# A change to a kernel

A Trainium2 kernel in raw Bass. Each change is traced through the code before it is run; then its result is given, and at the end why.

## The inputs

From the reference program:

~~~python
D_MODEL = 1024
BATCH = 1
SEQ = 512
DEPTH = 2
GRID_W = 64
CTX_LEN = 256
HEAD_DIM = 64
N_HEADS_TOTAL = D_MODEL // HEAD_DIM
A_HEADS = N_HEADS_TOTAL // 2
A_KV_HEADS = A_HEADS // 4
A_REP = A_HEADS // A_KV_HEADS
B_HEADS = N_HEADS_TOTAL // 4
C_HEADS = N_HEADS_TOTAL // 4
DIFF_DIM = HEAD_DIM // 2
WIN_H_MAX = 8
WIN_W = 16
Q_BLOCK = 128
FFN_DIM = ((8 * D_MODEL // 3 + 127) // 128) * 128
ROPE_THETA = 10000.0
EPS = 1e-6
IN_SIZES = (A_HEADS * HEAD_DIM, A_KV_HEADS * HEAD_DIM, A_KV_HEADS * HEAD_DIM,
            B_HEADS * HEAD_DIM, B_HEADS * HEAD_DIM, B_HEADS * HEAD_DIM,
            C_HEADS * HEAD_DIM, C_HEADS * HEAD_DIM, C_HEADS * HEAD_DIM)
IN_COLS = A_HEADS * HEAD_DIM + 2 * A_KV_HEADS * HEAD_DIM + 3 * B_HEADS * HEAD_DIM + 3 * C_HEADS * HEAD_DIM
CHUNK = 64
QBLOCK = 128
MIX_WIDTH = D_MODEL
CONV_WIDTH = MIX_WIDTH // 4
CONV_K = 3
ATT_WIDTH = (MIX_WIDTH - CONV_WIDTH) // 2
DSA_HEADS = ATT_WIDTH // HEAD_DIM
ROPE_DIM = HEAD_DIM // 4
def setup_inputs(seed=0):
    out = dict(first_inputs(seed))
    for name, value in second_inputs(seed + 1).items():
        if name != "x":
            out[name + "_2"] = value
    return out
def setup_inputs(seed=0):
    import zlib
    import numpy as np
    out = dict(_drawn_inputs(seed))
    spreads = {}
    factors = {'b_ada': 3.048,
     'g_norm1': 8.0,
     'gq_a': 8.0,
     'gk_a': 8.0,
     'gq_b': 8.0,
     'gk_b': 8.0,
     'rpb_b': 8.0,
     'gq_c': 8.0,
     'gk_c': 8.0,
     'lambda_q1': 8.0,
     'lambda_k1': 8.0,
     'lambda_q2': 8.0,
     'lambda_k2': 6.825,
     'g_subln': 21.672,
     'g_norm2': 8.0,
     'conv_b': 8.0,
     'rel_bias_2': 3.241}
    for name, (base, spread) in spreads.items():
        noise = np.random.default_rng([zlib.crc32(name.encode()), seed]).standard_normal(out[name].shape)
        drawn = base * np.exp(spread * noise) if base else spread * noise
        out[name] = __import__('jax').numpy.asarray(drawn.astype(out[name].dtype))
    for name, factor in factors.items():
        out[name] = (out[name] * factor).astype(out[name].dtype)
    return out
~~~

## The kernel

This version passes the check below. Parts that the changes do not touch are left out, as marked.

~~~python
import math
from contextlib import ExitStack
import numpy as np
import concourse.bass as bass
from concourse import mybir
F32 = mybir.dt.float32
F32R = mybir.dt.float32r
I32 = mybir.dt.int32
ALU = mybir.AluOpType
ACT = mybir.ActivationFunctionType
AX = mybir.AxisListType
P = 128
D = 1024
KT = D // P
SEQ = 512
CTX = 256
MEM = 256
DEPTH = 2
GRID_W = 64
# ... lines 20 to 23 left out
FT = FFN // P
# ... lines 25 to 33 left out
NRAW = 3
NSPLIT = 3
# ... lines 36 to 38 left out
    half = dim // 2
    inv = (10000.0 ** (-np.arange(0, half, 2, dtype=np.float32) / half)).astype(np.float32)
    t = np.arange(SEQ)
    row, col = (t // GRID_W).astype(np.float32), (t % GRID_W).astype(np.float32)
# ... lines 43 to 45 left out
def constant_arrays():
    i = np.arange(P)
    eye = (i[:, None] == i[None, :]).astype(np.float32)
    mean = np.full((P, P), 1.0 / D, np.float32)
    blk64 = (i[:, None] // 64 == i[None, :] // 64).astype(np.float32)
    blk32 = (i[:, None] // 32 == i[None, :] // 32).astype(np.float32)
    pair = np.zeros((P, P), np.float32)
    pair[i[::2] + 1, i[::2]] = -1.0
    pair[i[::2], i[::2] + 1] = 1.0
    half_d = np.zeros((P, P), np.float32)
    freq = np.zeros((P, 2), np.float32)
    half_i = np.zeros((P, P), np.float32)
    for mat, period, half, c in ((half_d, 64, 8, 0), (half_i, 32, 4, 1)):
# ... lines 59 to 64 left out
    q = np.arange(P) % 64
    start = np.clip(q - WIN_W // 2, 0, GRID_W - WIN_W)
    kc = np.arange(GRID_W)
# ... lines 68 to 74 stand in the diff
def param_columns():
# ... lines 76 to 83 left out
PCOL, NPARAM = param_columns()
NGRP = -(-NPARAM // P)
GAINS = ("gq_a", "gk_a", "gq_b", "gk_b", "gq_c", "gk_c", "g_subln")
# ... lines 87 to 115 left out
            add(("mix_in", l), "w_in_2", l, 0, KT, tile["pieces"])
# ... lines 117 to 124 left out
        for step in ffn_steps(GROUPS_2, 1):
# ... lines 126 to 132 left out
ADA_FIRST = 4
# ... lines 134 to 144 left out
TOKENS = {"x": SEQ, "c": CTX}
# ... lines 146 to 179 left out
    before = [m for m in range(j) if m % 2 == j % 2 and ("blk" in tiles[m] or is_value(tiles[m]))]
# ... lines 181 to 194 left out
INDEX_FIRST, CONV_STEP = 5, 17
# ... lines 196 to 203 left out
def build(nc, A, out, counts):
# ... lines 205 to 210 left out
    def mark(name, key, by=1):
        totals[name] = totals.get(name, 0) + by
        assert (name, key) not in marked, (name, key)
        marked.add((name, key))
        counts[name, key] = totals[name]
        return sems[name], by
    def at(name, key):
        if strict:
            return sems[name], counts[name, key]
        return sems[name], counts.get((name, key), 1)
    marked = set()
    strict = bool(counts)
    with ctx:
        def sb(name, shape, dt=F32, where=ctx):
            return where.enter_context(nc.sbuf_tensor(name, shape, dt))
        XT = sb("x_t", [P, KT, SEQ])
        CT = sb("ctx_t", [P, KT, CTX])
        HH = sb("h_hi", [P, KT, SEQ], F32R)
        HL = sb("h_lo", [P, KT, SEQ], F32R)
        RAW = sb("w_raw", [P, NRAW, KT, P])
        WH = sb("w_hi", [P, NSPLIT, KT, P], F32R)
        WL = sb("w_lo", [P, NSPLIT, KT, P], F32R)
# ... lines 233 to 239 stand in the diff
        SILU = sb("silu_c", [P, KT, 2])
        SILUS = sb("silu_split", [P, KT, 4], F32R)
        SEL = sb("sum_split", [4, 2])
        HG = sb("head_gain", [P, 2, len(GAINS)])
        LAM = sb("lam", [P, 2, 4])
        RELC = sb("rel_const", [P, 12])
# ... lines 246 to 252 left out
        IW = sb("idx_weights", [P, 4, 8])
# ... lines 254 to 269 stand in the diff
        def prm_range(name, i, n):
            c = PCOL[name][0] + i
            return PRM[:, :, :].rearrange("p g c -> p (g c)")[:, c:c + n]
        ph = ExitStack()
        XN = sb("x_nat", [P, 6, D], where=ph)
        PROWS = sb("param_rows", [P, NGRP, P], where=ph)
        RPBR, RELR = RSTD[0:120, 0:P], RSTD[0:12, P:SEQ]
        WA = sb("w_ada_first", [P, 4, KT, 4 * P], where=ph)
# ... lines 278 to 280 left out
        QK = sb("qk_t", [P, 13, SEQ + CTX], where=ph)
# ... lines 282 to 285 left out
        AROW = sb("ada_rows", [4, 4 * P], where=ph)
# ... lines 287 to 297 left out
        TBK = sb("rel_bias_t", [P, 6, 256], where=ph)
        DMASK = sb("sel_mask", [P, 4, SEQ], where=ph)
# ... lines 300 to 314 left out
        ph = ExitStack()
# ... lines 316 to 328 stand in the diff
                     "rot_done", "rope_step", "scores_done", "bias_step", "neg_max", "exp_done", "mix_step", "sum_recip", "recip_turned", "recip_copied",
# ... lines 330 to 351 left out
        def wide(slot):
# ... lines 353 to 363 stand in the diff
                            sp.dma_start(to, view).then_inc(*mark("rows_in", (name, a), 16))
                for i, name in enumerate(("lambda_q1", "lambda_k1", "lambda_q2", "lambda_k2")):
                    for l in range(DEPTH):
                        sp.dma_start(LAMV[:, l, i, :], A[name][l:l + 1, :].broadcast_to([P, 32])).then_inc(
# ... lines 368 to 376 stand in the diff
                        sp.wait_ge(*at("first_lo", 4 * ADA_FIRST - 1))
                    else:
                        sp.wait_ge(*at("h_hi", (("n1", "c", l), 0)))
                if n < 4:
                    sp.dma_start(ROPE[:, n, :], A["const_rope"][:, n, :]).then_inc(*mark("rope_in", (l, n), 16))
                    return
                if (l, n) == (0, 4):
                    sp.wait_ge(*at("pad_written", "rpb"))
                part, h = (n - 4) // B_HEADS, (n - 4) % B_HEADS
                row = (l * B_HEADS + h) * 15 + 1 - part
                sp.dma_start(TB[64 * part:64 * part + 64, h, :, :],
                             bass.AP(RPB_PAD.tensor, row * 64 * P + 63, [[P - 1, 64], [64 * P, 14], [1, 64]])).then_inc(
                                 *mark("tab_in", ("win", l) if n == 11 else (l, n), 16))
# ... lines 390 to 408 stand in the diff
                    src = pieces[0][2]
                    w = A[name][layer, :, src:src + P]
                    for half in range(2):
                        sp.dma_start(RAW[64 * half:64 * half + 64, c % NRAW, 0:4, :],
                                     w[256 * half:256 * half + 256, :].rearrange("(k p) n -> p k n", p=64)).then_inc(
# ... lines 414 to 417 left out
                if name == "w_ada":
                    src = pieces[0][2]
# ... lines 420 to 431 left out
        def tok(S):
            return TOK[:, RMS.index(S), 0:TOKENS[S[1]] // P]
        LN_MEAN, LN_VAR, LN_STD, LN_SHIFT = (TOK[:, len(RMS) + i, :] for i in range(4))
        def rms_bank(S):
# ... lines 436 to 443 stand in the diff
            return S[0] in ("ln2", "ln3") and k % 4 != 3
# ... lines 445 to 601 left out
        def _(pool):
# ... lines 603 to 607 left out
            for c, (name, _, _, nk, _) in enumerate(CHUNKS):
                if c in norms:
                    S = norms[c]
                    for k in range(KT):
                        if lo_on_pool(S, k):
                            pool.wait_ge(*at("h_hi", (S, k)))
                            nc.gpsimd.tensor_tensor(HL[:, k, :], XT[:, k, :], HH[:, k, :].bitcast(F32),
# ... lines 615 to 623 stand in the diff
            def stage_end():
# ... lines 625 to 635 left out
            def weights(c):
                w = (WH[:, c % NSPLIT], WL[:, c % NSPLIT])
                pe.wait_ge(*at("w_lo", c))
                return w
            def tile_t(c, out_ap, acts, T, nk=KT, normed=None):
                w = weights(c)
# ... lines 642 to 653 stand in the diff
                                             IDENT)
# ... lines 655 to 661 stand in the diff
                for t in range(column.shape[1]):
                    m = pe.matmul(PS[:, bank, t * P:(t + 1) * P], column[:, t:t + 1].broadcast_to([P, P]), IDENT, start=True,
                                  stop=True)
# ... lines 665 to 677 stand in the diff
                    pe.wait_ge(*at("v_copied" if is_value(tiles[p]) else "blk_std", (S, p)))
            def turn_values(S, j, T):
                for t in range(T // P):
                    m = pe.transpose(PS[:, 4 + j % 2, t * P:(t + 1) * P], SQ[j % 2][:, t * P:(t + 1) * P], IDENT)
                m.then_inc(*mark("v_turned", (S, j)))
            def ada_product(out_ap, hi, lo, j):
                for k in range(2):
                    for n, w in enumerate((hi, lo)):
                        m = pe.matmul(out_ap, SILUS[:, 2 * j + k, :], w[:, k, :], start=(j == 0 and k == 0 and n == 0),
                                      stop=(j == 3 and k == 1 and n == 1))
                return m
# ... lines 689 to 697 left out
            def ada_turn(rows, out):
                for n in range(4):
                    m = pe.matmul(out(n), rows[:, n * P:(n + 1) * P], SEL[:, :], start=True, stop=True)
                return m
# ... lines 702 to 858 left out
            def layer_norm(S, mem_tiles=None):
# ... lines 860 to 865 left out
                tok_sum(RSTD, 4, b + 3, 4).then_inc(*mark("stat_done", S))
# ... lines 867 to 870 left out
                pe.wait_ge(*at("tok_mean", S))
# ... lines 872 to 910 stand in the diff
                    attend(attention_plan_1(s, l))
                    stage_end()
                    out_proj(("out", s, l), IDS["out", s, l], TOKENS[s])
                    rms_stat(("n2", s, l))
# ... lines 915 to 921 stand in the diff
                        before_last=turn_mem if l == DEPTH - 1 else None)
                    if l + 1 < DEPTH:
                        rms_stat(("n1", s, l + 1))
# ... lines 925 to 930 stand in the diff
                            pe.wait_ge(*at("rope_step", (("mix_in", l), 2, "sum")))
                            pe.wait_ge(*at("v_copied", (("mix_in", l), 3)))
# ... lines 933 to 938 left out
                project(("mix_in", l), mixer_tiles(), IDS["mix_in", l], SEQ, {0: HALF_D, 2: HALF_I},
                        ("ln3", l - 1) if l else None, logits)
# ... lines 941 to 979 left out
        def _(act):
# ... lines 981 to 985 left out
            def split(c):
                nk = KT if CHUNKS[c][0] == "w_ada" else CHUNKS[c][3]
                act.wait_ge(*at(f"w_loaded{c % NRAW}", c))
                if c >= NSPLIT:
                    act.wait_ge(*at("w_used", c - NSPLIT))
                nc.scalar.activation(WH[:, c % NSPLIT, 0:nk, :], RAW[:, c % NRAW, 0:nk, :], ACT.Copy).then_inc(
                    *mark("w_hi", c))
# ... lines 993 to 1006 stand in the diff
                warmed.append(n)
                nc.scalar.activation(WARM[:, n:n + 1], EPSC[:, 0:1], ACT.Sqrt)
            def square(S, tile, k, ready):
                act.wait_ge(*ready)
                if k >= 4:
                    act.wait_ge(*at("sum_step", (S, max(k - 4, 1))))
                nc.scalar.activation(SQ4[k % 4][:, 0:tile.shape[1]], tile, ACT.Square).then_inc(*mark("sq_ready", (S, k)))
            def rms_std(S):
                act.wait_ge(*at("stat_done", S))
                nc.scalar.activation(tok(S), rms_sums(S), ACT.Sqrt, bias=EPSC[:, 0:1]).then_inc(
                    *mark("tok_std", S))
# ... lines 1018 to 1034 left out
                                act.wait_ge(*at("v_turned" if is_value(tiles[p]) else "blk_done", (S, p)))
# ... lines 1036 to 1196 left out
            def layer_norm(S, cs=None, evict=None):
# ... lines 1198 to 1205 left out
                for k in range(KT):
# ... lines 1207 to 1210 left out
                    nc.scalar.activation(XT[:, k, :], XT[:, k, :], ACT.Identity, bias=prm(name + "_b_2", S[1] * KT + k),
                                         scale=prm(name + "_g_2", S[1] * KT + k)).then_inc(*mark("x_ready", (S, k)))
                    if S != ("ln3", DEPTH - 1):
                        act.wait_ge(*at("x_ready", (S, k)))
                        nc.scalar.activation(HH[:, k, :], XT[:, k, :], ACT.Copy).then_inc(*mark("h_hi", (S, k)))
            act.dma_start(PACK[:, :], A["const_pack"]).then_inc(*mark("consts_in", "pack", 16))
            act.wait_ge(*at("zeroed", "prows"))
            pieces = [piece for name in FIRST_ROWS for piece in row_pieces(name)]
            for n, (a, to, view) in enumerate(pieces):
# ... lines 1220 to 1269 stand in the diff
                    out_proj(("out", s, l), IDS["out", s, l], TOKENS[s], XT if s == "x" else CT, rms=("n2", s, l))
# ... lines 1271 to 1281 left out
            for l in range(DEPTH):
                if l == 0:
                    act.dma_start(POSI[:, :], A["positions_2"][0:1, :].broadcast_to([P, SEQ])).then_inc(
                        *mark("tab_in", ("pos", l), 16))
# ... lines 1286 to 1293 stand in the diff
                        nc.scalar.activation(ROPE2[:, i, :], ROPE2[:, i, :], ACT.Sin).then_inc(*mark("trig_act", (l, i)))
# ... lines 1295 to 1306 left out
                project(("mix_in", l), mixer_tiles(), IDS["mix_in", l], SEQ, QK2, 0, beside)
# ... lines 1308 to 1348 left out
        def _(dve):
# ... lines 1350 to 1354 left out
            def own(name, key, ins):
                ins.then_inc(*mark(name, key))
                dve.wait_ge(*at(name, key))
            def lo(name, key, out_ap, full, hi):
                nc.vector.tensor_tensor(out_ap, full, hi.bitcast(F32), ALU.subtract).then_inc(*mark(name, key))
            def add_square(S, k, T, total):
                if k == 0:
                    return
                for m in ((0, 1) if k == 1 else (k,)):
                    dve.wait_ge(*at("sq_ready", (S, m)))
                own("sum_step", (S, "total" if k == KT - 1 else k), nc.vector.tensor_tensor(
                    total[:, 0:T], SQ4[0][:, 0:T] if k == 1 else total[:, 0:T], SQ4[k % 4][:, 0:T], ALU.add))
# ... lines 1367 to 1379 stand in the diff
                for k in range(KT + 1):
# ... lines 1381 to 1420 left out
                        own("rope_step", (S, j, "cos"), nc.vector.tensor_tensor(q, q, tables[:, t["rope"], 0:T], ALU.mult))
                        nc.vector.tensor_tensor(q, q, r, ALU.add).then_inc(*mark("rope_step", (S, j, "sum")))
# ... lines 1423 to 1455 left out
                own("sum_step", ((ln, "mean"), "total" if k == KT - 1 else k), nc.vector.tensor_tensor(
                    ACC[:, :], x[:, 0, :] if k == 1 else ACC[:, :], x[:, k, :], ALU.add))
                if k == KT - 1:
                    add_square((ln, "var"), k, T, RSTD)
            def out_proj(S, cs, T, x, gate, rms=None, ln=None):
                for n in range(KT):
                    residual(S, n, cs[n], PS[:, lin_bank(n), 0:T], n, T, x, gate(n), ALPHA)
                    beside_residual(S, n, n, T, x, rms, ln)
            def attend(att):
                S, steps, turns, groups, PTt = att["S"], att["steps"], att["turns"], att["groups"], att["PT"]
# ... lines 1466 to 1471 stand in the diff
                            ps = scores(att, i, lane)
# ... lines 1473 to 1483 left out
                                    own("bias_step", (S, i, lane, n), nc.vector.tensor_tensor_reduce(
                                        ps[:, a:b], ps[:, a:b], bias, 1.0, TAKEN, ALU.add, ALU.max, BMAX[:, c:c + 1]))
# ... lines 1486 to 1648 left out
            nc.vector.tensor_copy(PRM[:, 0, :], PS[:, 6, 0:P]).then_inc(*mark("param_step", "first_rows"))
            nc.vector.tensor_copy(PRM[:, PCOL["c"][0] // P, c0:c0 + 16], PS[:, 6, P + c0:P + c0 + 16]).then_inc(
                *mark("turned_taken", "first_rows"))
            dve.wait_ge(*at("consts_in", "pack"))
            own("param_step", "sel", nc.vector.tensor_tensor(SEL[:, :], IDENT[0:4, 0:2], IDENT[0:4, 2:4], ALU.add))
            def late_params():
# ... lines 1655 to 1663 stand in the diff
                for l in range(DEPTH):
                    v = LAMV[:, l, :, :].rearrange("p (a b) d -> p a b d", b=2)
                    own("param_step", ("lam_prod", l),
                        nc.vector.tensor_tensor(prod[:, l], v[:, :, 0, :], v[:, :, 1, :], ALU.mult))
                    nc.vector.tensor_reduce(LAM[:, l, 2:4], prod[:, l], AX.X, ALU.add).then_inc(
                        *mark("param_step", "lam_sum" if l else ("lam_sum", l)))
            def lam_ends():
                dve.wait_ge(*at("param_act", "lam_exp"))
                for l in range(DEPTH):
                    lam_init = 0.8 - 0.6 * math.exp(-0.3 * l)
                    own("param_step", ("lam_diff", l), nc.vector.tensor_tensor(LAM[:, l, 3:4], LAM[:, l, 1:2],
                                                                              LAM[:, l, 0:1], ALU.subtract))
                    own("param_step", ("neg_lam", l), nc.vector.tensor_scalar(LAM[:, l, 2:3], LAM[:, l, 3:4], -lam_init,
                                                                             None, ALU.add))
                    nc.vector.tensor_scalar(HG[:, l, 6:7], prm("gains", l * len(GAINS) + 6), 1.0 - lam_init, None,
                                            ALU.mult).then_inc(*mark("param_step", ("g_sub", l)))
# ... lines 1680 to 1683 left out
            def gain_mod(l, a, b):
                for w, name in enumerate(("g_norm1", "g_norm2")):
                    if not a <= 8 + 24 * w < b:
                        continue
                    for s in range(2):
# ... lines 1689 to 1716 stand in the diff
                                                    ALU.add).then_inc(*mark("bias_step", ("window", l, h)))
                        dve.wait_ge(*at("rope_in", (l, 3)))
# ... lines 1719 to 1723 left out
                for s in streams(l):
# ... lines 1725 to 1731 left out
                    out_proj(("out", s, l), IDS["out", s, l], TOKENS[s], CT if si else XT,
# ... lines 1733 to 1739 stand in the diff
                    norm(("n2", s, l), x, TOKENS[s], lambda k: GMOD[:, l, 1, si, k:k + 1],
                         lambda k: MOD[:, l, 24 + k, si:si + 1])
                    ffn(("ffn", s, l), IDS["ffn", s, l], TOKENS[s], l, GROUPS_1, 2, x,
                        lambda k: MOD[:, l, 40 + k, si:si + 1], rms=("n1", s, l + 1) if l + 1 < DEPTH else None,
                        first="x" if l == DEPTH - 1 else None, before_last=turn_mem if l == DEPTH - 1 else None)
                    stage_end()
            for l in range(DEPTH):
# ... lines 1747 to 1774 left out
                def beside(step):
# ... lines 1776 to 1781 left out
                    for n in index_logits(step):
# ... lines 1783 to 1792 left out
                        if h == 7:
                            last = DMASK[:, t, t * P:nk]
                            own("idx_step", (l, t, "causal"), nc.vector.tensor_tensor(last, last, CAUSAL, ALU.add))
                    if index_rounds(step) is not None:
# ... lines 1797 to 1800 left out
                            own("idx_step", (l, t, r, "out"), nc.vector.match_replace(sc, TOP8[:, :], sc, TAKEN))
# ... lines 1802 to 1814 stand in the diff
                    own("trig_step", (l, "float"), nc.vector.tensor_copy(TMP[0], POSI[:, :]))
                    angles((2, 3))
                project(("mix_in", l), mixer_tiles(), IDS["mix_in", l], SEQ, QK2, 0, ROPE2,
                        lambda t: DV[:, :, :] if t["kind"] == "dv" else VN2[:, :, t["col"]:t["col"] + P], beside)
# ... lines 1819 to 1864 left out
~~~

## The check

Each version is built for the chip and then run in the instruction-level simulator with its race detector on. The run must end, and the outputs must be finite and agree with the reference within bounds. A version can fail by a data race, a semaphore race, a deadlock, NaN or inf, wrong values, a read of memory that it has not written, or a refusal by the build. The simulator fills memory that was never written with NaN and refuses most reads of bytes that still belong to an earlier tile.

## Change 1, to the kernel above

~~~diff
--- before.py
+++ after.py
@@ -68,7 +68,8 @@
     inside = (kc[None, :] >= start[:, None]) & (kc[None, :] < start[:, None] + WIN_W)
     window = np.where(inside, 0.0, NEG).astype(np.float32)
     causal = np.where(i[None, :] // CHUNK <= i[:, None] // CHUNK, 0.0, NEG).astype(np.float32)
-    pack = np.concatenate([eye, mean, blk64, blk32, pair, half_d, half_i, causal, window, freq], axis=1)
+    head = np.tile(np.array([0.125, 1.0, 0.125, 1.0, 32.0 ** -0.5, 1.0], np.float32), (P, 1))
+    pack = np.concatenate([eye, eye[::-1], blk64, blk32, pair, half_d, half_i, causal, window, freq, head, mean[:, :1]], axis=1)
     ca, sa = axial_tables(64)
     cc, sc = axial_tables(32)
     return {"const_pack": pack, "const_rope": np.stack([ca, sa, cc, sc], axis=1)}
@@ -233,7 +234,7 @@
         ACC = sb("acc", [P, SEQ])
         RSTD = sb("rstd", [P, SEQ])
         WORK = sb("work", [P, 4 * 768])
-        PACK = sb("const_sb", [P, 8 * P + 64 + 2])
+        PACK = sb("const_sb", [P, 8 * P + 64 + 2 + 6 + 1])
         PRM = sb("params", [P, NGRP, P])
         MOD = sb("mod", [P, DEPTH, 48, 2])
         GMOD = sb("gain_mod", [P, DEPTH, 2, 2, KT])
@@ -254,16 +255,18 @@
         TOK = sb("tok_stats", [P, 11, 4])
         WARM = sb("table_warm", [P, 16])
         PS = ctx.enter_context(nc.psum_tensor("psum", [P, 8, 512], F32))
-        IDENT, MEAN, BLK64, BLK32, PAIR, HALF_D, HALF_I, CAUSAL = (PACK[:, i * P:(i + 1) * P] for i in range(8))
+        IDENT, FLIP, BLK64, BLK32, PAIR, HALF_D, HALF_I, CAUSAL = (PACK[:, i * P:(i + 1) * P] for i in range(8))
         WINDOW = PACK[:, 8 * P:8 * P + 64]
         FREQ = PACK[:, 8 * P + 64:8 * P + 66]
+        HEAD_SCALE = PACK[:, 8 * P + 66:8 * P + 72]
+        MEAN = PACK[:, 8 * P + 72:8 * P + 73]
         BLK = (BLK64, BLK32)
         SQ = [WORK[:, 512 * i:512 * i + 512] for i in range(2)]
         TMP = [WORK[:, 1024 + 512 * i:1536 + 512 * i] for i in range(2)]
         SQ4 = SQ + TMP
         MEMN = WORK[:, 0:2 * D].rearrange("p (i c) -> p i c", i=2)
         PROBS = {width: [WORK[:, width * i:width * (i + 1)] for i in range(4 * 768 // width)] for width in (512, 768)}
-        TMP_ROWS = [WORK[0:4, 512 * b:512 * b + 512] for b in range(ADA_FIRST)]
+        FIRST_ROW = WORK[0:4, 2048 + 3 * P:2048 + 7 * P]
         def prm(name, i):
             c = PCOL[name][0] + i
             return PRM[:, c // P, c % P:c % P + 1]
@@ -316,13 +319,13 @@
         OUTS = sb("out_nat", [P, 4, D], where=ph)
         ph.close()
         RPB_PAD = nc.dram_tensor("rpb_pad", (120, 64, P), F32).ap()
-        REL_PAD = nc.dram_tensor("rel_pad", (12, P, 384), F32).ap()
+        REL_PAD = nc.dram_tensor("rel_pad", (12, 384), F32).ap()
         for i in range(NRAW):
             sem(f"w_loaded{i}")
         for i in range(4):
             sem(f"ada_in{i}")
         for name in ("w_hi", "w_lo", "w_used", "stage_end", "consts_in", "lam_in", "rows_in", "first_rows_in", "x_in", "ctx_in", "mem_in",
-                     "bias_in", "rel_in", "rope_in", "tab_in", "bias2_in", "pad_written", "rel_written", "sq_summed", "zeroed", "x_ready", "ada_ready", "first_hi", "first_lo", "first_used", "ada_rows", "ada_turned", "ada_taken", "v_turned", "mem_hi_made", "mem_lo_made", "turned", "turned_taken", "param_step", "param_act",
+                     "bias_in", "rel_in", "rope_in", "tab_in", "bias2_in", "pad_written", "rel_written", "rel_flipped", "zeroed", "x_ready", "first_turned", "first_hi", "first_lo", "first_used", "ada_rows", "ada_turned", "ada_taken", "v_turned", "mem_hi_made", "mem_lo_made", "turned", "turned_taken", "param_step", "param_act",
                      "ada_done", "sq_ready", "sum_step", "stat_done", "tok_step", "tok_var", "tok_std", "tok_rstd", "tok_mean", "rstd_spread", "mean_spread",
                      "shift_done", "shifted", "norm_step", "norm_mid", "h_hi", "h_lo", "h_lo_pool",
                      "lin_done", "raw_copied", "raw_squared", "v_copied", "blk_done", "blk_std", "qk_step",
@@ -353,11 +356,21 @@
             return slot.rearrange("p k c -> p (k c)").rearrange("p (k n) -> p k n", n=4 * P)
         @block.sync
         def _(sp):
+            def gain_rows():
+                for l in range(DEPTH):
+                    for i, name in enumerate(GAINS):
+                        c = PCOL["gains"][0] + l * len(GAINS) + i
+                        w = A[name].shape[1]
+                        to = PROWS[c % P:c % P + 1, c // P, :].rearrange("p (r w) -> p r w", w=w)
+                        sp.dma_start(to, A[name][l:l + 1, :].unsqueeze(1).broadcast_to([1, P // w, w])).then_inc(
+                            *mark("rows_in", (name, l), 16))
             for i in range(4):
+                if i == 3:
+                    sp.wait_ge(*at("turned", "first_rows"))
+                    gain_rows()
                 w = A["w_ada"][0, :, i * 4 * P:(i + 1) * 4 * P].rearrange("(k p) n -> p k n", p=P)
                 sp.dma_start(WA[:, i, :, :], w).then_inc(*mark(f"ada_in{i}", "first", 16))
             def rest_of_rows():
-                sp.wait_ge(*at("turned", "first_rows"))
                 for name in PCOL:
                     if name not in FIRST_ROWS + ("gains",):
                         for a, to, view in row_pieces(name):
@@ -368,9 +381,7 @@
                             *mark("lam_in", "last" if (i, l) == (3, DEPTH - 1) else (name, l), 16))
                 sp.dma_start(RELC[:, :], bass.AP(A["rel_reversed"].tensor, 0, [[0, P], [REL_SIZE, 12]]),
                              allow_slow_non_contiguous=True).then_inc(*mark("rows_in", "rel_const", 16))
-                sp.wait_ge(*at("bias_in", "rpb"))
-                sp.dma_start(RPB_PAD, RPBR[:, :].unsqueeze(1).broadcast_to([120, 64, P])).then_inc(
-                    *mark("pad_written", "rpb", 16))
+            rest_of_rows()
             def table(l, n):
                 if n == 0:
                     if l == 0:
@@ -390,19 +401,15 @@
             tables = {IDS["qkv", "c", l][0] + TABLE_LAG + n: (l, n) for l in range(DEPTH) for n in range(12)}
             rel = IDS["ffn", "x", 0]
             for c, (name, layer, k0, nk, pieces) in enumerate(CHUNKS):
-                if c == NRAW:
-                    rest_of_rows()
                 if c - 1 in tables:
                     table(*tables[c - 1])
                 if c == rel[6]:
                     sp.wait_ge(*at("zeroed", "rows"))
                     sp.dma_start(RELR[:, 127:127 + REL_SIZE], A["rel_reversed"].rearrange("l h r -> (l h) r")).then_inc(
                         *mark("rel_in", "last", 16))
-                if c in rel[20:24]:
-                    n = 3 * (c - rel[20])
+                if c == rel[20]:
                     sp.wait_ge(*at("zeroed", "rel"))
-                    sp.dma_start(REL_PAD[n:n + 3], RELR[n:n + 3, :].unsqueeze(1).broadcast_to([3, P, 384])).then_inc(
-                        *mark("rel_written", "last" if n == 9 else n, 16))
+                    sp.dma_start(REL_PAD[:, :], RELR[:, :]).then_inc(*mark("rel_written", "last", 16))
                 if c >= NRAW:
                     sp.wait_ge(*at("w_lo", c - NRAW))
                 if name == "w_out":
@@ -436,8 +443,11 @@
             return 2 if S[0] == "n1" else 6
         def rms_sums(S):
             if S[0] == "n1" and S[2] == 0:
-                return PS[:, 0:TOKENS[S[1]] // P, 8 * int(S[1] == "c")]
+                return PS[:, int(S[1] == "c"), 0:TOKENS[S[1]] // P]
             return PS[:, rms_bank(S), 0:TOKENS[S[1]] // P]
+        FIRST_TURNS = (3, 3, 3, 3, 4, 5)
+        def first_squares(n):
+            return [(("n1", "xc"[m // KT], 0), m % KT) for m in (2 * n - 12, 2 * n - 11) if 0 <= m < 2 * KT]
         def ln_bank(S):
             return 0 if S[0] == "ln3" else 4
         def lo_on_pool(S, k):
@@ -615,9 +625,11 @@
                                                     ALU.subtract).then_inc(*mark("h_lo_pool", (S, k)))
                 nk = KT if name == "w_ada" else nk
                 pool.wait_ge(*at("w_hi", c))
-                nc.gpsimd.tensor_tensor(WL[:, c % NSPLIT, 0:nk, :], RAW[:, c % NRAW, 0:nk, :],
-                                        WH[:, c % NSPLIT, 0:nk, :].bitcast(F32), ALU.subtract).then_inc(
-                                            *mark("w_lo", c))
+                step = 2 if name in ("w_in", "w_in_2") else nk
+                for k in range(0, nk, step):
+                    m = nc.gpsimd.tensor_tensor(WL[:, c % NSPLIT, k:k + step, :], RAW[:, c % NRAW, k:k + step, :],
+                                                WH[:, c % NSPLIT, k:k + step, :].bitcast(F32), ALU.subtract)
+                m.then_inc(*mark("w_lo", c))
         @block.tensor
         def _(pe):
             stage = [0]
@@ -642,12 +654,12 @@
                 product(out_ap, lambda a, k: w[a][:, k, :], lambda b, k: acts[b][:, k, 0:T], nk, normed).then_inc(
                     *mark("w_used", c))
             H = (HH, HL)
-            def turn_in(S, n):
-                for i in range(n):
+            def turn_in(S, ns):
+                for i in ns:
                     for half in range(2):
-                        b = (2 * i + half) % 8
-                        if 2 * i + half >= 8:
-                            pe.wait_ge(*at("turned_taken", (S, 2 * i + half - 8)))
+                        b = (2 * i + half) % 4
+                        if 2 * i + half >= 4:
+                            pe.wait_ge(*at("turned_taken", (S, 2 * i + half - 4)))
                         rows = MEMN if S == "mem" else XN
                         for k in range(4):
                             m = pe.transpose(PS[:, b, k * P:(k + 1) * P], rows[:, i, (4 * half + k) * P:(4 * half + k + 1) * P],
@@ -655,7 +667,7 @@
                         m.then_inc(*mark("turned", (S, 2 * i + half)))
             def tok_sum(sums, n, bank, col):
                 for t in range(n):
-                    m = pe.matmul(PS[:, bank, col + t:col + t + 1], sums[:, t * P:(t + 1) * P], MEAN[:, 0:1], start=True,
+                    m = pe.matmul(PS[:, bank, col + t:col + t + 1], sums[:, t * P:(t + 1) * P], MEAN, start=True,
                                   stop=True)
                 return m
             def tok_rows(bank, column):
@@ -665,13 +677,17 @@
                 return m
             def rms_stat(S):
                 pe.wait_ge(*at("sum_step", (S, "total")))
-                tok_sum(ACC, TOKENS[S[1]] // P, rms_bank(S), 0).then_inc(*mark("stat_done", S))
+                bank = rms_bank(S)
+                if S[0] == "n1" and S[2] == 0:
+                    bank = int(S[1] == "c")
+                    pe.wait_ge(*at("turned_taken", ("in", 11)))
+                tok_sum(ACC, TOKENS[S[1]] // P, bank, 0).then_inc(*mark("stat_done", S))
             def spread(S):
                 pe.wait_ge(*at("tok_rstd", S))
                 tok_rows(7, tok(S)).then_inc(*mark("rstd_spread", S))
             def ln_shift(ln, S):
                 pe.wait_ge(*at("resid", (S, 0 if ln[0] != "ln3" else KT * (len(GROUPS_2) - 1))))
-                pe.matmul(PS[:, ln_bank(ln) + 2, :], MEAN, XT[:, 0, :], start=True, stop=True).then_inc(*mark("shift_done", ln))
+                pe.matmul(PS[:, ln_bank(ln) + 2, :], MEAN.broadcast_to([P, P]), XT[:, 0, :], start=True, stop=True).then_inc(*mark("shift_done", ln))
             def aux_bank_free(S, tiles, j):
                 p = aux_before(tiles, j)
                 if p is not None:
@@ -872,39 +888,40 @@
                 tok_rows(b + 1, LN_SHIFT).then_inc(*mark("mean_spread", S))
                 if mem_tiles is not None:
                     mem_tiles([2, 3])
+            def first_turn(b):
+                pe.wait_ge(*at("ada_rows", (0, b)))
+                ada_turn(FIRST_ROW, lambda n: PS[:, 4, 8 * b + 2 * n:8 * b + 2 * n + 2]).then_inc(*mark("first_turned", b))
             pe.wait_ge(*at("consts_in", "pack"))
             pe.wait_ge(*at("first_rows_in", "last"))
             pe.wait_ge(*at("zeroed", "prows"))
             pe.transpose(PS[:, 6, 0:P], PROWS[:, 0, :], IDENT)
             pe.transpose(PS[:, 6, P:2 * P], PROWS[:, PCOL["c"][0] // P, :], IDENT).then_inc(*mark("turned", "first_rows"))
-            pe.wait_ge(*at("x_in", "last"))
-            pe.wait_ge(*at("ctx_in", "last"))
             pe.wait_ge(*at("turned_taken", "first_rows"))
-            turn_in("in", 6)
-            pe.wait_ge(*at("turned_taken", ("in", 11)))
             pe.wait_ge(*at("param_step", "silu_lo"))
             for n in range(4 * ADA_FIRST):
                 pe.wait_ge(*at("first_lo", n))
-                ada_product(PS[0:4, 4 + n // 4, :], wide(WH[:, n % NSPLIT]), wide(WL[:, n % NSPLIT]), n % 4).then_inc(
-                    *mark("first_used", n))
-                S, k = ("n1", "xc"[n // KT], 0), n % KT
-                pe.wait_ge(*at("sq_ready", (S, k)))
-                for t in range(TOKENS[S[1]] // P):
-                    m = pe.matmul(PS[:, t, 8 * (n // KT):8 * (n // KT) + 1], SQ4[k % 4][:, t * P:(t + 1) * P], MEAN[:, 0:1], start=k == 0,
-                                  stop=k == KT - 1)
-                m.then_inc(*(mark("stat_done", S) if k == KT - 1 else mark("sq_summed", (S, k))))
-            for b in range(ADA_FIRST):
-                pe.wait_ge(*at("ada_rows", (0, b)))
-                m = ada_turn(TMP_ROWS[b], lambda n: PS[:, 4, 8 * b + 2 * n:8 * b + 2 * n + 2])
-            m.then_inc(*mark("ada_ready", "first"))
-            pe.wait_ge(*at("rows_in", "rel_const"))
-            pe.wait_ge(*at("first_rows_in", "gains"))
-            for g in range(1, NGRP):
-                m = pe.transpose(PS[:, 5, (g - 1) * P:g * P], PROWS[:, g, :], IDENT)
-            m.then_inc(*mark("turned", "params"))
+                r = (n + 2) % NSPLIT
+                ada_product(PS[0:4, 4 + n // 4, :], wide(WH[:, r]), wide(WL[:, r]), n % 4).then_inc(*mark("first_used", n))
+                for i, after in enumerate(FIRST_TURNS):
+                    if after == n:
+                        pe.wait_ge(*(at("x_in", 3) if i < 4 else at("ctx_in", 5)))
+                        turn_in("in", [i])
+                for S, k in first_squares(n - 1):
+                    if k == KT - 1:
+                        rms_stat(S)
+                if n % 4 == 1 and n > 4:
+                    first_turn(n // 4 - 1)
+            first_turn(ADA_FIRST - 1)
+            def late_params():
+                pe.wait_ge(*at("rows_in", "rel_const"))
+                for g in range(1, NGRP):
+                    m = pe.transpose(PS[:, 5, (g - 1) * P:g * P], PROWS[:, g, :], IDENT)
+                m.then_inc(*mark("turned", "params"))
             for l in range(DEPTH):
                 for s in ("c", "x"):
                     spread(("n1", s, l))
+                    if (s, l) == ("c", 0):
+                        late_params()
                     project(("qkv", s, l), qkv_tiles(s, l), IDS["qkv", s, l], TOKENS[s], {0: PAIR, 2: PAIR}, ("n1", s, l))
                     stage_end()
                 for s in streams(l):
@@ -915,7 +932,7 @@
                     stage_end()
                 def turn_mem():
                     pe.wait_ge(*at("mem_in", "last"))
-                    turn_in("mem", 2)
+                    turn_in("mem", range(2))
                 for s in streams(l):
                     spread(("n2", s, l))
                     ffn(("ffn", s, l), IDS["ffn", s, l], TOKENS[s], GROUPS_1, 2, ("n2", s, l),
@@ -925,6 +942,15 @@
                     stage_end()
             for l in range(DEPTH):
                 def logits(step):
+                    if CONV_STEP - 4 <= step < CONV_STEP - 1:
+                        pair = step - CONV_STEP + 4
+                        if pair == 0:
+                            pe.wait_ge(*at("bias2_in", (l, 5)))
+                            pe.wait_ge(*at("rope_step", (("mix_in", l), 7, "sin")))
+                        if pair == 2:
+                            pe.wait_ge(*at("bias_step", ("rel", l, 0)))
+                        pe.matmul(PS[:, 6 + pair % 2, :], FLIP, TBK[:, 2 * pair:2 * pair + 2, :], start=True, stop=True).then_inc(
+                            *mark("rel_flipped", (l, pair)))
                     for n in index_logits(step):
                         t, h = INDEX_STEPS[n]
                         if n == 0:
@@ -993,14 +1019,6 @@
             def split_ahead(c):
                 if c + AHEAD < len(CHUNKS):
                     split(c + AHEAD)
-            def gain_rows():
-                for l in range(DEPTH):
-                    for i, name in enumerate(GAINS):
-                        c = PCOL["gains"][0] + l * len(GAINS) + i
-                        w = A[name].shape[1]
-                        to = PROWS[c % P:c % P + 1, c // P, :].rearrange("p (r w) -> p r w", w=w)
-                        act.dma_start(to, A[name][l:l + 1, :].unsqueeze(1).broadcast_to([1, P // w, w])).then_inc(
-                            *mark("first_rows_in", "gains" if (l, i) == (DEPTH - 1, len(GAINS) - 1) else (name, l), 16))
             warmed = []
             def warm_sqrt():
                 n = len(warmed)
@@ -1220,50 +1238,55 @@
                 act.dma_start(to, view).then_inc(*mark("first_rows_in", "last" if n == len(pieces) - 1 else a, 16))
             for i in range(6):
                 src = A["x"][0, i * P:(i + 1) * P, :] if i < 4 else A["ctx"][0, (i - 4) * P:(i - 3) * P, :]
-                act.dma_start(XN[:, i, :], src).then_inc(*mark("x_in" if i < 4 else "ctx_in", "last" if i in (3, 5) else i, 16))
+                act.dma_start(XN[:, i, :], src).then_inc(*mark("x_in" if i < 4 else "ctx_in", i, 16))
             act.wait_ge(*at("zeroed", "rpb"))
             act.dma_start(RPBR[:, 48:79], A["rpb_b"].rearrange("l h a b -> (l h a) b")).then_inc(*mark("bias_in", "rpb", 16))
-            act.wait_ge(*at("turned", "first_rows"))
-            gain_rows()
             act.wait_ge(*at("turned_taken", "first_rows"))
             c0 = PCOL["c"][0] % P
             silu_in = PRM[:, PCOL["c"][0] // P, c0:c0 + 16].rearrange("p (s k) -> p k s", s=2)
             nc.scalar.activation(SILU[:, :, :], silu_in, ACT.Silu).then_inc(*mark("param_act", "silu"))
             act.wait_ge(*at("param_act", "silu"))
             nc.scalar.activation(SILUS[:, :, 0:2], SILU[:, :, :], ACT.Copy).then_inc(*mark("param_act", "silu_hi"))
+            def first_row(b):
+                act.wait_ge(*at("first_used", 4 * b + 3))
+                if b:
+                    act.wait_ge(*at("first_turned", b - 1))
+                nc.scalar.activation(FIRST_ROW, PS[0:4, 4 + b, :], ACT.Copy).then_inc(*mark("ada_rows", (0, b)))
             for n in range(4 * ADA_FIRST):
-                S, k = ("n1", "xc"[n // KT], 0), n % KT
-                if k == 0:
-                    act.wait_ge(*at("turned_taken", ("in", 11 if n else 7)))
-                if n >= 4:
-                    before = ("n1", "xc"[(n - 4) // KT], 0)
-                    act.wait_ge(*(at("stat_done", before) if (n - 4) % KT == KT - 1 else
-                                  at("sq_summed", (before, (n - 4) % KT))))
-                T = TOKENS[S[1]]
-                nc.scalar.activation(SQ4[k % 4][:, 0:T], (XT, CT)[n // KT][:, k, 0:T], ACT.Square).then_inc(
-                    *mark("sq_ready", (S, k)))
                 if n % 4 == 0:
                     act.wait_ge(*at(f"ada_in{n // 4}", "first"))
                 if n >= NSPLIT:
                     act.wait_ge(*at("first_used", n - NSPLIT))
-                nc.scalar.activation(wide(WH[:, n % NSPLIT]), WA[:, n // 4, n % 4 * 2:n % 4 * 2 + 2, :], ACT.Copy).then_inc(
+                nc.scalar.activation(wide(WH[:, (n + 2) % NSPLIT]), WA[:, n // 4, n % 4 * 2:n % 4 * 2 + 2, :], ACT.Copy).then_inc(
                     *mark("first_hi", n))
-            act.wait_ge(*at("stat_done", ("n1", "c", 0)))
-            for b in range(ADA_FIRST):
-                act.wait_ge(*at("first_used", 4 * b + 3))
-                nc.scalar.activation(TMP_ROWS[b], PS[0:4, 4 + b, :], ACT.Copy).then_inc(*mark("ada_rows", (0, b)))
-            rms_std(("n1", "c", 0))
-            rms_std(("n1", "x", 0))
+                if n == 4:
+                    act.wait_ge(*at("bias_in", "rpb"))
+                    act.dma_start(RPB_PAD, RPBR[:, :].unsqueeze(1).broadcast_to([120, 64, P])).then_inc(
+                        *mark("pad_written", "rpb", 16))
+                for S, k in first_squares(n):
+                    if S[1] == "c" and k < 4:
+                        m = KT - 4 + k
+                        act.wait_ge(*at("sum_step", (("n1", "x", 0), m if m < KT - 1 else "total")))
+                    T = TOKENS[S[1]]
+                    square(S, (XT if S[1] == "x" else CT)[:, k, 0:T], k, at("turned_taken", ("in", 7 if S[1] == "x" else 11)))
+                if n % 4 == 1 and n > 4:
+                    first_row(n // 4 - 1)
+                if n == 4 * ADA_FIRST - 2:
+                    rms_std(("n1", "x", 0))
+                    rms_std(("n1", "c", 0))
             for c in range(AHEAD):
+                act.wait_ge(*at("first_used", 4 * ADA_FIRST - NSPLIT + c))
                 split(c)
-            act.wait_ge(*at("param_step", "lam_sum"))
-            nc.scalar.activation(LAM[:, :, 0:2], LAM[:, :, 2:4], ACT.Exp).then_inc(*mark("param_act", "lam_exp"))
+            first_row(ADA_FIRST - 1)
             for l in range(DEPTH):
                 for s in ("c", "x"):
                     T, x = TOKENS[s], XT if s == "x" else CT
                     norm(("n1", s, l), T, lambda k: MOD[:, l, k, int(s == "c"):int(s == "c") + 1])
                     project(("qkv", s, l), qkv_tiles(s, l), IDS["qkv", s, l], TOKENS[s], QK, SEQ if s == "c" else 0)
                     stage_end()
+                if l == 0:
+                    act.wait_ge(*at("param_step", "lam_sum"))
+                    nc.scalar.activation(LAM[:, :, 0:2], LAM[:, :, 2:4], ACT.Exp).then_inc(*mark("param_act", "lam_exp"))
                 for s in streams(l):
                     attend(attention_plan_1(s, l))
                     stage_end()
@@ -1286,8 +1309,7 @@
                 if l == 0:
                     act.wait_ge(*at("rel_written", "last"))
                 for h in range(6):
-                    act.dma_start(TBK[:, h, :], bass.AP(REL_PAD.tensor, (l * 6 + h) * P * 384 + 127, [[383, P], [1, 256]])
-                                  ).then_inc(*mark("bias2_in", (l, h), 16))
+                    act.dma_start(TBK[:, h, :], bass.AP(REL_PAD.tensor, (l * 6 + h) * 384, [[1, P], [1, 256]])).then_inc(*mark("bias2_in", (l, h), 16))
                 def sines(tables):
                     for i in tables:
                         act.wait_ge(*at("trig_step", (l, i, "max")))
@@ -1367,13 +1389,13 @@
             def rms_rstd(S):
                 dve.wait_ge(*at("tok_std", S))
                 nc.vector.reciprocal(tok(S), tok(S)).then_inc(*mark("tok_rstd", S))
-            def turn_in(S, n, dst):
-                for i in range(n):
+            def turn_in(S, ns, dst):
+                for i in ns:
                     for half in range(2):
                         dve.wait_ge(*at("turned", (S, 2 * i + half)))
                         d, t = dst(i)
                         nc.vector.tensor_copy(d[:, 4 * half:4 * half + 4, t * P:(t + 1) * P],
-                                              PS[:, (2 * i + half) % 8, :].rearrange("p (k c) -> p k c", c=P)).then_inc(
+                                              PS[:, (2 * i + half) % 4, :].rearrange("p (k c) -> p k c", c=P)).then_inc(
                                                   *mark("turned_taken", (S, 2 * i + half)))
             def norm(S, src, T, gain, bias):
                 dve.wait_ge(*at("rstd_spread", S))
@@ -1466,6 +1488,8 @@
                 prob = att["prob"]
                 w = att["nt"] * P
                 for i in range(len(steps) + 5):
+                    if S == ("att", "x", 0) and i == 2:
+                        lam_ends()
                     if i < len(steps):
                         st = steps[i]
                         for lane in range(2):
@@ -1655,9 +1679,9 @@
                 dve.wait_ge(*at("turned", "params"))
                 own("param_step", "prm", nc.vector.tensor_copy(PRM[:, 1:NGRP, :], PS[:, 5, 0:(NGRP - 1) * P].rearrange(
                     "p (g c) -> p g c", c=P)))
-                for i, scale in enumerate((0.125, 1.0, 0.125, 1.0, 32.0 ** -0.5, 1.0)):
-                    src = prm_range("gains", 0, 2 * len(GAINS)).rearrange("p (l i) -> p l i", i=len(GAINS))[:, :, i]
-                    nc.vector.tensor_scalar(HG[:, :, i], src, scale, None, ALU.mult).then_inc(*mark("param_step", ("hg", i)))
+                src = prm_range("gains", 0, 2 * len(GAINS)).rearrange("p (l i) -> p l i", i=len(GAINS))[:, :, 0:6]
+                own("param_step", "hg", nc.vector.tensor_tensor(
+                    HG[:, :, 0:6], src, HEAD_SCALE.unsqueeze(1).broadcast_to([P, 2, 6]), ALU.mult))
             def lam_sums():
                 prod = WORK[:, 2048 + 2 * P:2048 + 3 * P].rearrange("p (l a d) -> p l a d", l=2, a=2)
                 dve.wait_ge(*at("lam_in", "last"))
@@ -1689,28 +1713,35 @@
                         nc.vector.scalar_tensor_tensor(GMOD[:, l, w, s, :], MOD[:, l, 8 + 24 * w:16 + 24 * w, s], 1.0,
                                                        prm_range(name, l * KT, KT), ALU.add, ALU.mult).then_inc(
                                                            *mark("param_step", ("gmod", l, w, s)))
-            turn_in("in", 6, lambda i: (XT, i) if i < 4 else (CT, i - 4))
             dve.wait_ge(*at("param_act", "silu_hi"))
             lo("param_step", "silu_lo", SILUS[:, :, 2:4], SILU[:, :, :], SILUS[:, :, 0:2])
             for n in range(4 * ADA_FIRST):
                 dve.wait_ge(*at("first_hi", n))
-                lo("first_lo", n, wide(WL[:, n % NSPLIT]), WA[:, n // 4, n % 4 * 2:n % 4 * 2 + 2, :], wide(WH[:, n % NSPLIT]))
-            lam_sums()
-            dve.wait_ge(*at("ada_ready", "first"))
+                r = (n + 2) % NSPLIT
+                lo("first_lo", n, wide(WL[:, r]), WA[:, n // 4, n % 4 * 2:n % 4 * 2 + 2, :], wide(WH[:, r]))
+                for i, after in enumerate(FIRST_TURNS):
+                    if after == n:
+                        turn_in("in", [i], lambda i: (XT, i) if i < 4 else (CT, i - 4))
+                for S, k in first_squares(n):
+                    if S[1] == "c" and k == 1:
+                        dve.wait_ge(*at("stat_done", ("n1", "x", 0)))
+                    add_square(S, k, TOKENS[S[1]], ACC)
+            rms_rstd(("n1", "x", 0))
+            rms_rstd(("n1", "c", 0))
+            dve.wait_ge(*at("first_turned", ADA_FIRST - 1))
             own("param_step", ("mod", 0), take_mod(0, 0, 4 * ADA_FIRST, PS[:, 4, 0:8 * ADA_FIRST]))
             gain_mod(0, 0, 4 * ADA_FIRST)
-            late_params()
-            rms_rstd(("n1", "c", 0))
-            rms_rstd(("n1", "x", 0))
+            dve.wait_ge(*at("param_step", ("gmod", 0, 0, 1)))
             for l in range(DEPTH):
                 for s in ("c", "x"):
                     si = int(s == "c")
                     x = CT if si else XT
                     norm(("n1", s, l), x, TOKENS[s], lambda k: GMOD[:, l, 0, si, k:k + 1],
                          lambda k: MOD[:, l, k, si:si + 1])
+                    if (s, l) == ("c", 0):
+                        late_params()
+                        lam_sums()
                     if not si:
-                        if l == 0:
-                            lam_ends()
                         dve.wait_ge(*at("tab_in", ("win", l)))
                         for h in range(B_HEADS):
                             nc.vector.tensor_tensor(TB[:, h], TB[:, h], WINDOW.unsqueeze(1).broadcast_to([P, 14, 64]),
@@ -1733,7 +1764,7 @@
                              lambda k: MOD[:, l, 16 + k, si:si + 1], rms=("n2", s, l))
                     stage_end()
                 def turn_mem():
-                    turn_in("mem", 2, lambda i: (CT, i))
+                    turn_in("mem", range(2), lambda i: (CT, i))
                 for s in streams(l):
                     si = int(s == "c")
                     x = CT if si else XT
@@ -1802,13 +1833,18 @@
                         if r == TOPK // 8 - 1:
                             own("idx_step", (l, t, "mask"), nc.vector.tensor_scalar(sc, sc, TAKEN / 2, NEG, ALU.is_gt,
                                                                                    ALU.mult))
+                    if CONV_STEP - 3 <= step < CONV_STEP:
+                        pair = step - CONV_STEP + 3
+                        ps = PS[:, 6 + pair % 2, :].rearrange("p (h c) -> p h c", h=2)
+                        dve.wait_ge(*at("rel_flipped", (l, pair)))
+                        nc.vector.tensor_copy(TBK[:, 2 * pair:2 * pair + 2, 0:P], ps[:, :, 0:P]).then_inc(
+                            *mark("bias_step", ("rel_low", l, pair)))
+                        nc.vector.tensor_tensor(TBK[:, 2 * pair:2 * pair + 2, P:2 * P], ps[:, :, P:2 * P],
+                                                CAUSAL.unsqueeze(1).broadcast_to([P, 2, P]), ALU.add).then_inc(
+                                                    *mark("bias_step", ("rel", l, pair)))
                     if step == CONV_STEP:
                         short_conv()
                     if step == CONV_STEP + 2:
-                        dve.wait_ge(*at("bias2_in", (l, 5)))
-                        for h in range(6):
-                            nc.vector.tensor_tensor(TBK[:, h, P:2 * P], TBK[:, h, P:2 * P], CAUSAL, ALU.add).then_inc(
-                                *mark("bias_step", ("causal", l, h)))
                         nc.vector.tensor_copy(DMASK[:, 0, 0:P], CAUSAL).then_inc(*mark("bias_step", ("first", l)))
                 if l == 0:
                     dve.wait_ge(*at("tab_in", ("pos", l)))
~~~

### Trace

**1. The hunks in order.**
- `pack`: `eye[::-1]` takes the old `mean` slot; `head` (6 columns) and `mean[:, :1]` are appended. PACK grows to 8·128+64+2+6+1 = 1097 columns.
- WORK: `TMP_ROWS` becomes a single `FIRST_ROW`, columns 2432:2944.
- `REL_PAD` shrinks to (12, 384). `sq_summed` and `ada_ready` go; `rel_flipped` and `first_turned` come.
- SP: `gain_rows` moves here, before WA load 3. `rest_of_rows` follows at once; the RPB_PAD write leaves.
- `rms_sums`: banks 0 and 1. New `FIRST_TURNS` and `first_squares`.
- Pool: `w_in` splits run in steps of 2.
- PE: turns use banks 0..3, the opening is interleaved, `late_params` follows `spread`, and flips use banks 6/7.
- ACT: interleaved opening, RPB_PAD DMA, later `lam_exp`, new TBK source.
- DVE: interleaved opening; `late_params` and `lam_sums` after norm c, `lam_ends` inside attend, flip evacuation.

**2. Constants.** Eight 128-wide matrices, then window 64, freq 2, head 6, mean 1 match the slices 1024, 1088, 1090:1096 and 1096:1097. `MEAN.broadcast_to([P, P])` gives a stationary operand of 1/D in all places, equal to the old matrix. `HEAD_SCALE` broadcast to [P,2,6] matches HG[:, :, 0:6], with the six old factors in order.

**3. Relative bias.** The old TBK read was base + 127 + 383p + c over rows of 384, so rel[127−p+c]. The new read is rel[p+c]. The highest index is 127+255 = 382, inside 384. FLIP has a one where p = 127−m, so the product gives rel[127−m+c], the old value. Pair 0 goes to bank 6, pair 1 to bank 7, pair 2 to bank 6 after `at("bias_step", ("rel", l, 0))`, which is marked after the `rel_low` read of the same bank. PE steps are 13, 14, 15 and DVE steps 14, 15, 16, so no cycle arises. The DVE overwrites TBK only after `rel_flipped`, hence after the PE's reads. The causal add still covers columns 128:256. PE waits for all six loads through `("bias2_in", (l, 5))`. Output [P,512] holds one bank, and the moving [P,2,256] has the same 512 elements. Earlier users of banks 6/7 are covered by `rope_step (7,"sin")` as far as printed; their other users are left out.

**4. Weight slots in the opening.** r = (n+2)%3 gives n=0 slot 2, n=1 slot 0, n=8 slot 1, n=13/14/15 slots 0/1/2. ACT waits `first_used` n−3 before rewriting. `split(c)` waits `first_used` 13+c: c=0 slot 0, c=1 slot 1. Each is exactly the last reader. Pool writes WL after `w_hi`, which follows that wait.

**5. Squares.** `first_squares`: n=6 gives x0,x1; n=9 x6,x7; n=10 c0,c1; n=13 c6,c7. SQ4[k%4] reuse: x4 and x5 wait sum 1, x6 waits sum 2, x7 waits sum 3. c0 waits sum x4, c1 x5, c2 x6, c3 "total". Every old reader is covered. ACC is shared: DVE waits `stat_done` x before c k=1. PE issues that statistic at n=10, after product 10, which needs only `first_lo` 10, already marked in the same DVE trip. No cycle. `rms_stat(c)` comes at PE n=14; ACT's `rms_std` pair stands after `first_hi` 14, so PE can reach it.

**6. Could the row turns deadlock or collide?** ACT marks `ada_rows` 0,1,2 at n=5,9,13, each after `first_used` 4b+3. PE turns them at the same n, and the last after the loop. ACT rewrites FIRST_ROW for b≥1 only after `first_turned` b−1. PE's first turn writes bank 4 after ACT's read of bank 4. FIRST_ROW is clear of SQ4 (0:2048) and the lambda products (2304:2432). ACT at n=5 has no squares to wait for, and at n=9 its squares need DVE sums of n=7. The chain advances.

**7. Input turns.** Chunk i=0..3 follow n=3 on both PE and DVE, i=4 follows 4, i=5 follows 5. Banks 0..3 are reused after `turned_taken` four back. Statistics go to banks 0 and 1 only after `("in", 11)`. The waits `x_in` 3 and `ctx_in` 5 count every DMA (64 and 32).

**8. SP rows.** `gain_rows` writes PROWS after `("turned", "first_rows")`, which orders it after PE's first reads. `rest_of_rows` follows in the same queue program. The `rel_const` wait takes the full `rows_in` total, so partial DMA completions cannot meet it. SP issues all of these before any wait on later work, so PE's wait cannot cycle.

**9. Pool split.** Four instructions on the same partitions, with the increment on the last. The Trainium skill's "GPSIMD Engine Reference" says a core begins N+1 when its share of N is done and warns about reads across cores. Here each core keeps its own partitions, so that warning does not apply; each core takes its shares in order, so completion of the last covers the earlier ones. nk=8 divides by 2.

**10. `late_params` moved past norm c: is bank 5 safe?** PE transposes groups into bank 5; ACT's earlier read of bank 5 (`first_row(1)`) is behind `ada_rows`. DVE reads it after norm c. PE then enters `project`, whose auxiliary outputs use `4 + j % 2` at least for values, and `aux_bank_free` waits only for an earlier tile of like parity. So the first odd tile depends on some other wait for DVE's copy. The rotation of tile 0 needs DVE work after `late_params` and may supply it, if the context tiles have a rotation at all; the order in `project` is left out. This stays open as a possible race.

**11. Phase memory.** PROWS lies in the phase that QK replaces. QK is written from PE projections issued after the transposes, so that closes. Where LAMV lies is left out; `lam_sums` now reads it later, while SP's tables wait on `first_lo` 15. This too cannot be closed from printed lines.

**12. Lambda.** ACT's Exp waits `lam_sum`, marked by DVE before its project of c. `lam_ends` runs at i=2 of the x attention, after Exp in ACT's order, so no deadlock. If `streams(0)` began with "c", that attention would read LAM too early; its definition is left out.

**13. RPB_PAD.** ACT issues it after `bias_in`; `table` waits `pad_written`. REL_PAD writes once after `zeroed` "rel", and ACT waits `rel_written`.

**14. Weighing.** No fault is certain. The opening, slot rotation and flip all close by count. The riskiest access is DVE's read of bank 5 in `late_params` against the first odd auxiliary tile; no printed line closes it. If the version fails, a data race is the likeliest kind. The forecast is a pass.

Verdict before the run: it passes the check (chance of passing: 62 in 100).

### Result

The version failed with a data race.

~~~text
PsumBankConflict: PSUM bank conflict (core 0): PE WRITE(psum) and the earlier DVE READ(psum) both use PSUM bank 5, partitions 0-31, and nothing orders them: the earlier instruction is DVE instruction #72 and engine PE is only synchronized with DVE instructions through #71.
Prior Instruction I-30288 : DVE TensorCopy wait:S[turned]>=14 out=[dt.float32@params_set+128:[[640, 128], [1, 512]]] in=[dt.float32@psum_set+2560:[[4096, 128], [1, 512]]]  update:S[param_step]++1
Current Instruction I-3337 :  PE Matmult wait:S[raw_squared]>=2 out=[dt.float32@psum_set+2560:[[4096, 128], [1, 256]]] in=[dt.float32@work_set+512:[[3072, 128], [1, 256]], dt.float32@const_sb_set+256:[[1097, 128], [1, 128]]] start_tensor_calc=True stop_tensor_calc=True tile_size=(128, 128) tile_position=(0, 0)  update:S[blk_done]++1
~~~

## Trying a fix

Step 10 found this. DVE #72, the `turned>=14` TensorCopy, is the "prm" copy from bank 5; PE's `raw_squared>=2` matmul, with BLK64 at column 256, is the odd auxiliary tile. PE knows DVE only through #71. Waiting for "lam_sum" covers that copy and step 11's open LAMV reads.

~~~diff
--- before.py
+++ after.py
@@ -918,4 +918,5 @@
                     m = pe.transpose(PS[:, 5, (g - 1) * P:g * P], PROWS[:, g, :], IDENT)
                 m.then_inc(*mark("turned", "params"))
+                pe.wait_ge(*at("param_step", "lam_sum"))
             for l in range(DEPTH):
                 for s in ("c", "x"):
~~~

PE now enters the first projection only after the DVE has completed the bank 5 copy and the lambda sums. Before that point the DVE needs `rstd_spread`, `turned`, ACT's `h_hi` and SP's row loads, none of which depends on what PE does after the new wait, so no cycle shows in printed lines. No count or allocation changes. The remaining risk is a fault hidden behind this one, chiefly flips in banks 6 and 7 against left-out users, or the table loads against LAMV. Chance of passing: 77 in 100.

The patched version passed the check.

The run confirms the wait closes the bank 5 conflict; it was not run on a chip. It orders more than this conflict needs: a wait for `("param_step", "prm")` would cover the copy, though that was not run, while the wait tried also holds PE's first context projection behind the lambda sums. "step 11's open LAMV reads" goes too far: the wait holds only PE and what waits for PE, and without the value of `TABLE_LAG` the printed lines do not show that SP's first table loads come after it. LAMV's place is a guess at left-out lines.

## Why change 1 failed

The deciding rule, from the message and the Trainium skill's PSUM page: two engines may not use one bank and quadrant unordered. Before the change, DVE ran `late_params()` ahead of `rms_rstd(("n1", "c", 0))`, so the `tok_rstd` wait in `spread` covered the copy. The page says an actual overlap raises `PSUM_COLLISION` and corrupts reads, so a chip could end in that error or wrong values; this was not run on one.

The trace in hindsight. Step 10 reached the right place. It then let "The rotation of tile 0 needs DVE work after `late_params` and may supply it" stand as possible cover, and step 14 leaned on it. That rotation does not exist in the context projection, where `qkv_tiles` sets every `rope` to None, so it cannot precede tile 1's block sum on PE.

The printed code pointed the other way. `before = [m for m in range(j) if m % 2 == j % 2` is empty for j = 1, and `if p is not None` skips the wait. What step 10 missed is the comparison with the old order, in which the copy stood ahead of the `tok_rstd` that `spread` waits for. The change put the whole norm between them, and no new wait took its place.

Step 14's "No fault is certain" and its pass forecast therefore gave an unclosed bank reuse too little weight. The possible trouble with `streams(0)` in step 12 did not show: the patched version keeps those lines unchanged and passed. The question of LAMV in step 11 did not show either, but the added wait also holds PE behind `lam_sums`, so that run does not test the change's own order there.

To carry over. When a change moves a PSUM evacuation later on its engine, find the semaphore that used to carry its completion to the next writer of that bank, and check that it is still marked after the copy or that another wait orders that writer after the copy. A bank rotation that waits only for its own earlier tiles does not protect its first use.
